# Rescheduling the modulation-weight blocks across the two-slot weight ring, with explicit slot and rank bookkeeping

A Trainium2 kernel in raw Bass, reviewed for correctness before it was run.

## The reference

~~~python
import math
import jax, jax.numpy as jnp
from jax import lax
import numpy as np
D_MODEL = 1024
BATCH = 1
SEQ = 512
DEPTH = 1
N_MOD = 6
GLA_HEADS = 4
GLA_DK = D_MODEL // 2
GLA_DV = D_MODEL
GLA_HEAD_K = GLA_DK // GLA_HEADS
GLA_HEAD_V = GLA_DV // GLA_HEADS
GLA_LOWRANK = 16
GLA_TAU = 16.0
GLA_CHUNK = 64
DIL_PATTERNS = ((128, 1), (512, 4), (2048, 16))
DIL_GROUPS = len(DIL_PATTERNS)
DIL_HEADS_PER_GROUP = 8
DIL_HEAD_DIM = 64
DIL_HEADS = DIL_GROUPS * DIL_HEADS_PER_GROUP
DIL_WIDTH = DIL_HEADS * DIL_HEAD_DIM
DIL_OUT = DIL_HEADS_PER_GROUP * DIL_HEAD_DIM
DIL_BLOCK = 128
REL_BUCKETS = 32
REL_MAX_DIST = 2048
IN_SPLITS = (GLA_DK, GLA_DK, GLA_DV, GLA_DV, GLA_LOWRANK, DIL_WIDTH, DIL_WIDTH, DIL_WIDTH, D_MODEL, D_MODEL)
IN_COLS = sum(IN_SPLITS)
MOE_GROUPS = 4
MOE_EXPERTS = 8
MOE_TOPK = 2
MOE_FF = D_MODEL // 2
LN_EPS = 1e-5
kernel_name = "hybrid_gla_dilated_attn_hmoe_deepnorm"
def layer_norm(x, g, b):
    xf = x.astype(jnp.float32)
    mu = jnp.mean(xf, -1, keepdims=True)
    var = jnp.mean(jnp.square(xf - mu), -1, keepdims=True)
    return ((xf - mu) * lax.rsqrt(var + LN_EPS) * g + b).astype(x.dtype)
def t5_bucket(dist):
    exact = REL_BUCKETS // 2
    d = jnp.maximum(dist, 1).astype(jnp.float32)
    large = exact + (jnp.log(d / exact) / math.log(REL_MAX_DIST / exact) * (REL_BUCKETS - exact)).astype(jnp.int32)
    large = jnp.minimum(large, REL_BUCKETS - 1)
    return jnp.where(dist < exact, dist, large)
def gla(q, k, v, r, lr, w_gate, b_gate, norm_g):
    B, S, _ = q.shape
    n = S // GLA_CHUNK
    log_a = jax.nn.log_sigmoid((lr @ w_gate + b_gate).astype(jnp.float32)) / GLA_TAU
    def chunks(t, hd):
        return t.reshape(B, n, GLA_CHUNK, GLA_HEADS, hd).transpose(1, 0, 3, 2, 4)
    qc = chunks(q * GLA_HEAD_K ** -0.5, GLA_HEAD_K)
    kc = chunks(k, GLA_HEAD_K)
    vc = chunks(v, GLA_HEAD_V)
    gc = chunks(log_a, GLA_HEAD_K)
    causal = jnp.tril(jnp.ones((GLA_CHUNK, GLA_CHUNK), bool))
    def step(state, inp):
        qi, ki, vi, gi = inp
        b = jnp.cumsum(gi, axis=-2)
        o_inter = jnp.einsum('bhck,bhkv->bhcv', qi * jnp.exp(b), state)
        diff = jnp.where(causal[:, :, None], b[:, :, :, None, :] - b[:, :, None, :, :], -jnp.inf)
        att = jnp.einsum('bhtk,bhtsk,bhsk->bhts', qi, jnp.exp(diff), ki)
        o_intra = jnp.einsum('bhts,bhsv->bhtv', att, vi)
        b_last = b[:, :, -1:, :]
        state = state * jnp.exp(b_last)[:, :, 0, :, None] + jnp.einsum('bhsk,bhsv->bhkv', ki * jnp.exp(b_last - b), vi)
        return state, o_inter + o_intra
    state0 = jnp.zeros((B, GLA_HEADS, GLA_HEAD_K, GLA_HEAD_V), jnp.float32)
    _, o = lax.scan(step, state0, (qc, kc, vc, gc))
    o = o.transpose(1, 0, 3, 2, 4).reshape(B, S, GLA_HEADS, GLA_HEAD_V)
    o = o * lax.rsqrt(jnp.mean(o * o, -1, keepdims=True) + LN_EPS) * norm_g.reshape(GLA_HEADS, GLA_HEAD_V)
    o = o * jax.nn.silu(r.astype(jnp.float32)).reshape(B, S, GLA_HEADS, GLA_HEAD_V)
    return o.reshape(B, S, GLA_DV).astype(q.dtype)
def dilated_group(q, k, v, bias_table, window, dilation):
    B, S, H, Dh = q.shape
    L = S // dilation
    nb = -(-L // DIL_BLOCK)
    Lp = nb * DIL_BLOCK
    def to_blocks(t):
        t = t.reshape(B, L, dilation, H, Dh).transpose(0, 2, 3, 1, 4)
        t = jnp.pad(t, ((0, 0), (0, 0), (0, 0), (0, Lp - L), (0, 0)))
        return t.reshape(B, dilation, H, nb, DIL_BLOCK, Dh)
    def with_prev(t):
        prev = jnp.pad(t, ((0, 0), (0, 0), (0, 0), (1, 0), (0, 0), (0, 0)))[:, :, :, :-1]
        return jnp.concatenate([prev, t], axis=-2)
    qb = to_blocks(q)
    kk = with_prev(to_blocks(k))
    vv = with_prev(to_blocks(v))
    s = jnp.einsum('brhnqe,brhnke->brhnqk', qb, kk).astype(jnp.float32) * Dh ** -0.5
    qi = jnp.arange(DIL_BLOCK)[:, None]
    kj = jnp.arange(2 * DIL_BLOCK)[None, :]
    m = qi + DIL_BLOCK - kj
    n_steps = window // dilation
    band = (m >= 0) & (m <= n_steps)
    key_pos = jnp.arange(nb)[:, None, None] * DIL_BLOCK - DIL_BLOCK + kj[None]
    valid = band[None] & (key_pos >= 0)
    bucket = t5_bucket(jnp.clip(m, 0, n_steps) * dilation)
    bias = jnp.transpose(bias_table[bucket], (2, 0, 1)).astype(jnp.float32)
    s = jnp.where(valid, s + bias[:, None], -jnp.inf)
    mx = jnp.max(s, axis=-1, keepdims=True)
    p = jnp.exp(s - mx)
    den = jnp.sum(p, axis=-1, keepdims=True)
    o = jnp.einsum('brhnqk,brhnke->brhnqe', p / den, vv)
    lse = (mx + jnp.log(den))[..., 0]
    o = o.reshape(B, dilation, H, Lp, Dh)[:, :, :, :L].transpose(0, 3, 1, 2, 4).reshape(B, S, H, Dh)
    lse = lse.reshape(B, dilation, H, Lp)[..., :L].transpose(0, 3, 1, 2).reshape(B, S, H)
    return o, lse
def dilated_attention(q, k, v, rel_bias):
    B, S = q.shape[:2]
    outs, lses = [], []
    for g, (window, dilation) in enumerate(DIL_PATTERNS):
        table = rel_bias[:, g * DIL_HEADS_PER_GROUP:(g + 1) * DIL_HEADS_PER_GROUP]
        o, lse = dilated_group(q[:, :, g], k[:, :, g], v[:, :, g], table, window, dilation)
        outs.append(o)
        lses.append(lse)
    wts = jax.nn.softmax(jnp.stack(lses), axis=0)
    out = jnp.einsum('gbsh,gbshe->bshe', wts, jnp.stack(outs))
    return out.reshape(B, S, DIL_OUT).astype(q.dtype)
def mixer_sublayer(u, w_in, w_gla_gate, b_gla_gate, gla_norm, w_proj_gla, w_proj_attn, w_out, rel_bias):
    B, S, _ = u.shape
    z = u @ w_in
    cuts = np.cumsum(IN_SPLITS)[:-1].tolist()
    qa, ka, va, ra, lra, qd, kd, vd, ga, gd = jnp.split(z, cuts, axis=-1)
    y_gla = gla(qa, ka, va, ra, lra, w_gla_gate, b_gla_gate, gla_norm)
    hs = (B, S, DIL_GROUPS, DIL_HEADS_PER_GROUP, DIL_HEAD_DIM)
    y_att = dilated_attention(qd.reshape(hs), kd.reshape(hs), vd.reshape(hs), rel_bias)
    merged = jax.nn.sigmoid(ga) * (y_gla @ w_proj_gla) + jax.nn.sigmoid(gd) * (y_att @ w_proj_attn)
    return merged @ w_out
def hier_moe(u, w_rg, b_rg, w_re, b_re, w_gate, w_up, w_down):
    B, S, D = u.shape
    xf = u.reshape(-1, D)
    N = xf.shape[0]
    g_logits = (xf @ w_rg + b_rg).astype(jnp.float32)
    g_prob = jax.nn.softmax(g_logits, -1)
    g_val, g_idx = lax.top_k(g_prob, 1)
    e_logits = (xf @ w_re + b_re).astype(jnp.float32).reshape(N, MOE_GROUPS, MOE_EXPERTS)
    e_in = jnp.take_along_axis(e_logits, g_idx[:, :, None], axis=1)[:, 0]
    top_v, top_i = lax.top_k(e_in, MOE_TOPK)
    top_w = jax.nn.softmax(top_v, -1)
    e_w = jnp.sum(jax.nn.one_hot(top_i, MOE_EXPERTS, dtype=jnp.float32) * top_w[..., None], axis=1)
    combine = jax.nn.one_hot(g_idx[:, 0], MOE_GROUPS, dtype=jnp.float32)[:, :, None] * (g_val * e_w)[:, None, :]
    out = jnp.zeros((N, D), jnp.float32)
    for g in range(MOE_GROUPS):
        h = jax.nn.silu(jnp.einsum('nd,edf->nef', xf, w_gate[g])) * jnp.einsum('nd,edf->nef', xf, w_up[g])
        out = out + jnp.einsum('nef,ne,efd->nd', h, combine[:, g], w_down[g])
    return out.reshape(B, S, D).astype(u.dtype)
def setup_inputs(seed: int = 0) -> dict:
    key = jax.random.key(seed)
    ks = jax.random.split(key, 24)
    beta = (8.0 * DEPTH) ** -0.25
    f32 = jnp.float32
    def nrm(k, shape, scale):
        return jax.random.normal(k, shape, f32) * scale
    starts = np.concatenate([[0], np.cumsum(IN_SPLITS)])
    col_scale = np.ones(IN_COLS, np.float32)
    col_scale[starts[2]:starts[3]] = beta
    col_scale[starts[7]:starts[8]] = beta
    Ld = DEPTH
    return {
        "x": nrm(ks[0], (BATCH, SEQ, D_MODEL), 1.0),
        "c": nrm(ks[1], (BATCH, D_MODEL), 1.0),
        "rel_bias": nrm(ks[2], (REL_BUCKETS, DIL_HEADS), 0.1),
        "w_ada": nrm(ks[3], (Ld, D_MODEL, N_MOD * D_MODEL), D_MODEL ** -0.5),
        "b_ada": nrm(ks[4], (Ld, N_MOD * D_MODEL), 0.02),
        "w_in": nrm(ks[5], (Ld, D_MODEL, IN_COLS), D_MODEL ** -0.5) * jnp.asarray(col_scale),
        "w_gla_gate": nrm(ks[6], (Ld, GLA_LOWRANK, GLA_DK), GLA_LOWRANK ** -0.5),
        "b_gla_gate": nrm(ks[7], (Ld, GLA_DK), 0.1),
        "gla_norm": 1.0 + nrm(ks[8], (Ld, GLA_DV), 0.02),
        "w_proj_gla": nrm(ks[9], (Ld, GLA_DV, D_MODEL), GLA_DV ** -0.5 * beta),
        "w_proj_attn": nrm(ks[10], (Ld, DIL_OUT, D_MODEL), DIL_OUT ** -0.5 * beta),
        "w_out": nrm(ks[11], (Ld, D_MODEL, D_MODEL), D_MODEL ** -0.5 * beta),
        "ln1_g": 1.0 + nrm(ks[12], (Ld, D_MODEL), 0.02),
        "ln1_b": nrm(ks[13], (Ld, D_MODEL), 0.02),
        "w_router_group": nrm(ks[14], (Ld, D_MODEL, MOE_GROUPS), D_MODEL ** -0.5),
        "b_router_group": nrm(ks[15], (Ld, MOE_GROUPS), 0.01),
        "w_router_expert": nrm(ks[16], (Ld, D_MODEL, MOE_GROUPS * MOE_EXPERTS), D_MODEL ** -0.5),
        "b_router_expert": nrm(ks[17], (Ld, MOE_GROUPS * MOE_EXPERTS), 0.01),
        "w_exp_gate": nrm(ks[18], (Ld, MOE_GROUPS, MOE_EXPERTS, D_MODEL, MOE_FF), D_MODEL ** -0.5),
        "w_exp_up": nrm(ks[19], (Ld, MOE_GROUPS, MOE_EXPERTS, D_MODEL, MOE_FF), D_MODEL ** -0.5 * beta),
        "w_exp_down": nrm(ks[20], (Ld, MOE_GROUPS, MOE_EXPERTS, MOE_FF, D_MODEL), MOE_FF ** -0.5 * beta),
        "ln2_g": 1.0 + nrm(ks[21], (Ld, D_MODEL), 0.02),
        "ln2_b": nrm(ks[22], (Ld, D_MODEL), 0.02),
    }
def reference(x, c, rel_bias, w_ada, b_ada, w_in, w_gla_gate, b_gla_gate, gla_norm, w_proj_gla, w_proj_attn,
              w_out, ln1_g, ln1_b, w_router_group, b_router_group, w_router_expert, b_router_expert,
              w_exp_gate, w_exp_up, w_exp_down, ln2_g, ln2_b):
    alpha = (2.0 * DEPTH) ** 0.25
    for l in range(DEPTH):
        mods = jax.nn.silu(c) @ w_ada[l] + b_ada[l]
        sh1, sc1, g1, sh2, sc2, g2 = [m[:, None, :] for m in jnp.split(mods, N_MOD, axis=-1)]
        u = x * (1.0 + sc1) + sh1
        y = mixer_sublayer(u, w_in[l], w_gla_gate[l], b_gla_gate[l], gla_norm[l], w_proj_gla[l],
                           w_proj_attn[l], w_out[l], rel_bias)
        x = layer_norm(alpha * x + g1 * y, ln1_g[l], ln1_b[l])
        u = x * (1.0 + sc2) + sh2
        y = hier_moe(u, w_router_group[l], b_router_group[l], w_router_expert[l], b_router_expert[l],
                     w_exp_gate[l], w_exp_up[l], w_exp_down[l])
        x = layer_norm(alpha * x + g2 * y, ln2_g[l], ln2_b[l])
    return x
_drawn_inputs = setup_inputs
def setup_inputs(seed=0):
    import zlib
    import numpy as np
    out = dict(_drawn_inputs(seed))
    spreads = {}
    factors = {'rel_bias': 106.578,
     'b_ada': 3.659,
     'b_gla_gate': 7.172,
     'gla_norm': 94.371,
     'b_router_group': 200.0,
     'b_router_expert': 32.228,
     'ln2_g': 20.763,
     'ln2_b': 21.341,
     'w_proj_attn': 2.899,
     'ln1_g': 2.69}
    for name, (base, spread) in spreads.items():
        noise = np.random.default_rng([zlib.crc32(name.encode()), seed]).standard_normal(out[name].shape)
        drawn = base * np.exp(spread * noise) if base else spread * noise
        out[name] = __import__('jax').numpy.asarray(drawn.astype(out[name].dtype))
    for name, factor in factors.items():
        out[name] = (out[name] * factor).astype(out[name].dtype)
    return out
~~~

## The kernel before

This version passed the check below.

Parts that the change does not touch are left out, as marked.

~~~python
import concourse.bass as bass
from concourse import mybir
from contextlib import ExitStack
import math
import numpy as np
P = 128
D = 1024
S = 512
KD = D // P
NT = S // P
N_MOD = 6
GH, GDK, GDV = 4, 128, 256
CHUNK, SUB = 64, 16
NCH, NSUB = S // CHUNK, CHUNK // SUB
LOWRANK, TAU = 16, 16.0
GROUPS, HPG, DH = 3, 8, 64
STEP = (1, 4, 4)
BUCKETS, MAX_DIST = 32, 2048
MASKED = -1.0e30
EPS = 1e-5
ALPHA = 2.0 ** 0.25
EG, EPG = 4, 8
NE = EG * EPG
FF = D // 2
C = 128
MAX_EXTRA = 8
NCHUNK = NE + MAX_EXTRA + 1
CLAMP = 40.0
QA, KA, VA, RA = 0, 512, 1024, 2048
LRA = 3072
QD = LRA + LOWRANK
KDL, VD = QD + 1536, QD + 3072
GA = VD + 1536
GD = GA + D
IDENT, ONES, TRI, GMASK, RESET, FIRST4, FIRST32, E128, J8, EVEN, TOKID, I32 = np.cumsum(
    [0, 128, 128, 128, 64, 512, 4, 32, 32, 8, 4, 4]).tolist()
NCONST = I32 + 32
JB = (384, 256, 256)
JOFF = (0, 384, 640)
NJ = 896
# ... lines 41 to 62 left out
def bias_selectors():
    sel = np.zeros((BUCKETS + 1, NJ), np.float32)
    for g, (first, last, unit, every) in enumerate(((255, 128, 1, 1), (127, 127, 4, 1), (127, 127, 4, 4))):
        for j in range(JB[g]):
            m = first - j
# ... lines 68 to 72 left out
def build(nc, x, c_col, rel_bias, w_ada, b_ada, w_in, w_gla_gate, b_gla, gla_norm, w_pg, w_pa, w_out,
          ln1_g, ln1_b, w_router, b_router, w_gate, w_up, w_down, ln2_g, ln2_b, const, bias_sel, out):
    f32, u32 = mybir.dt.float32, mybir.dt.uint32
    ALU, ACT, AX = mybir.AluOpType, mybir.ActivationFunctionType, mybir.AxisListType
    ctx = ExitStack()
    BASE = 16512
    def at(name, kb, shape, dt=f32):
        return nc.alloc_sbuf_tensor_at(name, shape, dt, offset=BASE + int(kb * 1024))
    def sem(name):
        return ctx.enter_context(nc.semaphore(name))
    def dram(name, shape, dt=f32):
        return nc.dram_tensor(name, shape, dt, kind="Internal").ap()
    uT = at("uT", 0, [P, KD, S])
    mT = at("mT", 0, [P, KD, S])
    ring = [at(f"ring{i}", 16 + 16 * i, [P, 8, 512]) for i in range(2)]
    qaT = at("qaT", 48, [P, GH, S])
    kaT = at("kaT", 56, [P, GH, S])
# ... lines 90 to 110 left out
    KI = at("KI", 152, [P, NCH, NSUB, CHUNK])
# ... lines 112 to 119 left out
    PT = [at(f"PT{i}", 152 + 12 * i, [P, 8, P]) for i in range(2)]
    OW = DH + 2
# ... lines 122 to 139 left out
    FD = FF // P
# ... lines 141 to 161 left out
    sm = at("sm", 206, [P, 192])
    csil, ccol = sm[:, 0:8], sm[:, 8:16]
    bgl = sm[:, 16:20]
    Dl = sm[:, 20:28]
# ... lines 166 to 180 left out
    ps = ctx.enter_context(nc.psum_tensor("ps", [P, 8, 512], f32))
    def bank(i):
        return ps[:, i, :]
    bvec_d = dram("bvec_d", [HPG, NJ])
    brep_d = [dram(f"brep_d{g}", [P, HPG * JB[g]]) for g in range(GROUPS)]
    att_d = [dram(f"att_d{g}", [S, HPG * OW]) for g in range(2)]
    u2_d = dram("u2_d", [S, D])
    x1_d = dram("x1_d", [S, D])
    ids_d = dram("ids_d", [NCHUNK * C, 1])
    y_d = dram("y_d", [(NCHUNK - 1) * C, D])
    def cols(w, c0, n=512):
        return w[:, c0:c0 + n].rearrange("(k p) n -> p k n", p=P)
    items = []
    def ada(b):
        items.append(("dve", cols(w_ada, 512 * b), ("ada", b)))
    def zblk(name, c0):
        items.append(("pe", cols(w_in, c0), (name, c0)))
    for b in range(4):
        ada(b)
    zblk("qa", QA), zblk("ka", KA)
    zblk("va", VA), zblk("va", VA + 512), zblk("ra", RA), zblk("ra", RA + 512)
    for g in range(GROUPS):
        zblk("qd", QD + 512 * g), zblk("kd", KDL + 512 * g), zblk("vd", VD + 512 * g)
    for n, c0 in enumerate((GA, GA + 512, GD, GD + 512)):
        zblk("ga" if n < 2 else "gd", c0)
        ada(4 + 2 * n), ada(5 + 2 * n)
    items.append(("pe", cols(w_pg, 0), ("pg", 0)))
    items.append(("pe", cols(w_pg, 512), ("pg", 512)))
    items.append(("pe", w_pa.rearrange("(k p) n -> p k n", p=P), ("pa", 0)))
    items.append(("pe", cols(w_out, 0), ("wo", 0)))
    items.append(("pe", cols(w_out, 512), ("wo", 512)))
    dve_rank = {}
    for n, it in enumerate(items):
        if it[0] == "dve":
            dve_rank[n] = len(dve_rank)
    ada_item = {it[2][1]: n for n, it in enumerate(items) if it[2][0] == "ada"}
    outs = [("uT", k, None) for k in range(KD)]
    steps = [("ada", b) for b in range(4)] + [("z", n) for n in range(KD)]
    def z(o):
        outs.append(o)
        steps.append(("z", len(outs) - 1))
    def block_outs(n, kind):
        return [(kind, q, n) for q in range(4)]
    queue = []
    for n, it in enumerate(items):
        if it[0] == "pe" and it[2][0] in ("qa", "ka", "va", "ra", "qd", "kd", "vd", "ga", "gd"):
            queue.append(block_outs(n, it[2][0]))
    gla_q, att_q, gate_q = queue[:6], queue[6:15], queue[15:]
    z(("lra", 0, None))
    for o in sum(gla_q, []):
        z(o)
    g0 = sum(att_q[0:3], [])
    for h in range(GH):
        z(("gp", h, None))
        steps.append(("gla_args", h))
        z(g0[3 * h]), z(g0[3 * h + 1])
        steps.append(("gla_kt", h))
        steps.append(("gla_kv", h))
        z(g0[3 * h + 2])
        steps.append(("gla_o", h))
    for k in range(KD):
        z(("yT", k, None))
    for g in range(2):
        zs = sum(att_q[3 * g + 3:3 * g + 6], [])
        for j in range(HPG):
            a = g * HPG + j
            if a and j == 0:
                steps.append(("PV", a - 1))
            steps.append(("S", a))
            z(zs.pop(0))
            steps.append(("T", a))
            if j:
                steps.append(("PV", a - 1))
            if j % 2:
                z(zs.pop(0))
    zs, aq = sum(gate_q, []), list(range(4, 12))
    for j in range(HPG):
        a = 2 * HPG + j
        if j == 0:
            steps.append(("PV", a - 1))
            z(zs.pop(0))
        steps.append(("S", a))
        if j:
            z(zs.pop(0))
        if j != 1:
            steps.append(("ada", aq.pop(0)))
        steps.append(("T", a))
        if j:
            steps.append(("PV", a - 1))
        z(zs.pop(0))
    steps.append(("PV", 3 * HPG - 1))
    steps.append(("ada", aq.pop(0)))
    pgn = [n for n, it in enumerate(items) if it[2][0] == "pg"]
    pan = [n for n, it in enumerate(items) if it[2][0] == "pa"][0]
    won = [n for n, it in enumerate(items) if it[2][0] == "wo"]
    for ct in range(KD):
        z(("pg", ct, pgn[ct // 4]))
    steps.append(("combine", 0))
    for t in range(4):
        z(("yattT", t, None))
    for ct in range(KD):
        z(("pa", ct, pan))
    steps.append(("xload", 0))
    for t in range(NT):
        for half in range(2):
            z(("wo", 2 * t + half, won[half]))
    LAST = {}
    for i, o in enumerate(outs):
        if o[2] is not None:
            LAST[o[2]] = i
    DVE_OUT = ("ra", "gp", "pg", "pa", "wo")
    def freed(i):
        e = outs[i][0] in DVE_OUT
        return e, sum((o[0] in DVE_OUT) == e for o in outs[:i + 1])
    ring_in = [sem(f"ring_in{i}") for i in range(2)]
    ring_dve = sem("ring_used_by_dve")
    small_in, x_load, gn_in, lraw_in, bpad_in = sem("small_in"), sem("x_load"), sem("gn_in"), sem("lraw_in"), [sem("bpad_in0"), sem("bpad_in1")]
    ada_sum, ada_ps, ada_out, bpad_use = sem("ada_sum"), sem("ada_ps"), sem("ada_out"), sem("bpad_used")
    csil_act, csil_rdy = sem("csil_act"), sem("csil_rdy")
    u_rdy = sem("u_rdy")
    out_rdy, out_act, out_dve, sig_rdy = sem("out_rdy"), sem("out_freed_act"), sem("out_freed_dve"), sem("sig_rdy")
    bias_ps, bvec_rdy, bvec_out, bias_in, bias_use = sem("bias_ps"), sem("bvec_rdy"), sem("bvec_out"), sem("bias_in"), sem("bias_used")
    bsel_in, brep_in = sem("bsel_in"), sem("brep_in")
    relb_one = sem("relb_one")
    gla_abs, gla_ln, gla_arg, gla_exp, gla_fac = sem("gla_abs"), sem("gla_ln"), sem("gla_arg"), sem("gla_exp"), sem("gla_fac")
    kt_ps, kt_sb, kv_ps, at_ps, st_sb, at_sb, o_ps, ssq_rdy, y_rdy = (sem(n) for n in (
        "kt_ps", "kt_sb", "kv_ps", "gatt_ps", "state_sb", "gatt_sb", "gla_o_ps", "ssq_rdy", "gla_y"))
    s_ps, s_sb, p_sb, pt_ps, pt_sb, pv_ps, og_rdy = (sem(n) for n in (
        "s_ps", "s_sb", "p_sb", "pt_ps", "pt_sb", "pv_ps", "og_rdy"))
    att_st = [sem("att_store0"), sem("att_store1")]
# ... lines 311 to 332 left out
    def wait(eng, s, v):
        if not isinstance(v, int) or v > 0:
            eng.wait_ge(s, v)
    def freed_wait(pe, i):
# ... lines 337 to 340 left out
        r = STEP[g]
        return v if r == 1 else v.rearrange("p (l r) -> p r l", r=r)
    def perm_out(v, g):
        r = STEP[g]
        return v if r == 1 else v.rearrange("p (r l) -> p r l", r=r)
    def token_tile(k, g, t):
        if g == 0:
            return uT[:, k, P * t:P * t + P]
        return uT[:, k, :].rearrange("p (l r) -> p r l", r=4)[:, t, :]
    def group_of(n):
        c0 = items[n][2][1]
        return (c0 - QD) % 1536 // 512
    def pair_count(eng):
        return eng.value_load(tab_u[0:1, NCHUNK:NCHUNK + 1], min_val=NE // 2, max_val=(NE + MAX_EXTRA) // 2)
    block = ctx.enter_context(nc.Block())
    @block.sync
    def _(sp):
        sp.dma_start(ccol, c_col).then_inc(small_in, 16)
        sp.dma_start(cst[:, :], const).then_inc(small_in, 16)
        sp.dma_start(bgl, b_gla).then_inc(small_in, 16)
        sp.dma_start(wgg[:, :], w_gla_gate).then_inc(small_in, 16)
        sp.dma_start(brt, b_router.unsqueeze(0).broadcast_to([P, EG + NE])).then_inc(small_in, 16)
        def item(n):
            if n >= 2:
                m = n - 2
                if items[m][0] == "dve":
                    sp.wait_ge(ring_dve, dve_rank[m] + 1)
                else:
                    sp.wait_ge(out_rdy, LAST[m] + 1)
            kind = items[n][2][0]
            dst = ring[n % 2][:, :, :]
            if kind == "pa":
                dst = dst.rearrange("p (k a) n -> p k (a n)", a=2)
            if kind == "ada":
                b = items[n][2][1]
                if b >= 2:
                    sp.wait_ge(bpad_use, b - 1)
                if b == 4:
                    sp.wait_ge(pv_ps, 2 * HPG)
                sp.wait_ge(zero_rdy, 1 if b < 4 else 2)
                sp.dma_start(bpad[b % 2][0:1, :], b_ada[:, 512 * b:512 * b + 512]).then_inc(bpad_in[b % 2], 16)
            sp.dma_start(dst, items[n][1]).then_inc(ring_in[n % 2], 16)
        n_items = len(items)
        for n in range(n_items):
            item(n)
            if n == 1:
                sp.dma_start(x_in[:, :, :], x.rearrange("(t p) d -> p t d", p=P)).then_inc(x_load, 16)
                sp.dma_start(lra_w[:, :, :], cols(w_in, LRA, LOWRANK)).then_inc(lraw_in, 16)
                sp.dma_start(gn_b[:, :], gla_norm.broadcast_to([P, D])).then_inc(gn_in, 16)
        def load(dst, w, e, done):
            src = w[e] if isinstance(e, int) else w[bass.ds(e, 1)].rearrange("e k n -> (e k) n")
            sp.dma_start(dst[:, :, :], src.rearrange("(k p) n -> p k n", p=P)).then_inc(done, 16)
        def load_up(e, c):
            v = w_up[e] if isinstance(e, int) else w_up[bass.ds(e, 1)].rearrange("e k n -> (e k) n")
            v = v.rearrange("(k p) n -> p k n", p=P)
            for h, used in enumerate((m_up0, m_up)):
                wait(sp, used, c)
                sp.dma_start(wu[:, 4 * h:4 * h + 4, :], v[:, 4 * h:4 * h + 4, :]).then_inc(wui[h], 16)
        def load_down(e, c):
            v = w_down[e] if isinstance(e, int) else w_down[bass.ds(e, 1)].rearrange("e k n -> (e k) n")
            v = v.rearrange("(k p) n -> p k n", p=P)
            for h, used in enumerate((m_y0, m_y)):
                wait(sp, used, c)
                sp.dma_start(wd[:, :, 512 * h:512 * h + 512], v[:, :, 512 * h:512 * h + 512]).then_inc(wdi[h], 16)
        sp.wait_ge(out_rdy, len(outs))
        load(wg[0], w_gate, 0, wgi[0])
        load_up(0, 0)
        sp.wait_ge(lg_ps, 1)
        sp.wait_ge(x1_st, 16 * NT)
        load_down(0, 0)
        load(wg[1], w_gate, 1, wgi[1])
        sp.wait_ge(m_gate, 1)
        load(wg[0], w_gate, 2, wgi[0])
        load_up(1, 1)
        load_down(1, 1)
        sp.wait_ge(tab_rdy, 1)
        with sp.Fori(1, pair_count(sp)) as i:
            for s in range(2):
                c = 2 * i + s
                e = sp.value_load(tab_u[0:1, bass.ds(c, 1)], min_val=0, max_val=NE - 1)
                e1 = sp.value_load(tab_u[0:1, bass.ds(c + 1, 1)], min_val=0, max_val=NE - 1)
                sp.wait_ge(m_gate, c)
                load(wg[1 - s], w_gate, e1, wgi[1 - s])
                load_up(e, c)
                load_down(e, c)
    @block.gpsimd
    def _(pool):
        def link(ins):
            own["pool"] += 1
            ins.then_inc(pool_own, 1)
            pool.wait_ge(pool_own, own["pool"])
        link(pool.memset(bpad[0][:, :], 0.0))
# ... lines 433 to 452 left out
        def load_bias(g):
# ... lines 454 to 457 left out
            n = JB[g] - P
            src = bass.AP(brep_d[g].tensor, P - 1, [[HPG * JB[g] - 1, P], [JB[g], HPG], [1, n]])
            pool.dma_start(bias[:, :, 0:n], src).then_inc(bias_in, 16)
        load_bias(0)
        load_bias(1)
# ... lines 463 to 478 left out
        pool.wait_ge(yatt_rdy, 1)
        pool.wait_ge(out_rdy, [i for i, o in enumerate(outs) if o[0] == "yattT"][-1] + 1)
        pool.dma_start(ln_g[:, :], ln1_g.broadcast_to([P, D])).then_inc(ln_in, 16)
        pool.dma_start(ln_b[:, :], ln1_b.broadcast_to([P, D])).then_inc(ln_in, 16)
        pool.wait_ge(out_rdy, [i for i, o in enumerate(outs) if o[0] == "pa"][-1] + 1)
        pool.dma_start(wr_sb[:, :, :], w_router.rearrange("(k p) n -> p k n", p=P)).then_inc(ln_in, 16)
        for t in range(NT):
# ... lines 486 to 520 left out
                                        bass.IndirectOffsetOnAxis(ap=slot_u[:, k * NT + t:k * NT + t + 1], axis=0)
                                        ).then_inc(fin_in[t % 2], 16)
    @block.tensor
    def _(pe):
        def tile_product(dst, lhs, rhs, n, done=None):
            for k in range(n):
                last = pe.matmul(dst, lhs(k), rhs(k), start=(k == 0), stop=(k == n - 1))
            if done is not None:
                last.then_inc(done, 1)
            return last
        pe.wait_ge(relb_one, 1)
        pe.wait_ge(bsel_in, 32)
        for g in range(GROUPS):
            dst = bank(2)[0:HPG, 0:JB[0]] if g == 0 else bank(3)[0:HPG, JOFF[g] - JOFF[1]:JOFF[g] - JOFF[1] + JB[g]]
            last = pe.matmul(dst, relb[:, HPG * g:HPG * g + HPG], bsel_sb[:, JOFF[g]:JOFF[g] + JB[g]],
                             start=True, stop=True)
        last.then_inc(bias_ps, 1)
        pe.wait_ge(small_in, 80)
        def out_step(i):
            kind, q, n = outs[i]
            dst = bank(i % 2)
            freed_wait(pe, i)
            if n is not None:
                pe.wait_ge(ring_in[n % 2], 16 * (n // 2 + 1))
            w = ring[n % 2] if n is not None else None
            qc = slice(P * q, P * q + P)
            if kind == "uT":
                pe.wait_ge(u_rdy, NT)
                for t in range(NT):
                    last = pe.transpose(dst[:, P * t:P * t + P], u_nat[:, t, P * q:P * q + P], ident)
            elif kind == "yT":
                pe.wait_ge(y_rdy, GH)
                for t in range(NT):
                    last = pe.transpose(dst[:, P * t:P * t + P], va[:, t, P * q:P * q + P], ident)
            elif kind == "yattT":
                pe.wait_ge(yatt_rdy, 1)
                yv = yatt[:, :, :, :].rearrange("p t h e -> p t (h e)")
                for t in range(NT):
                    last = pe.transpose(dst[:, P * t:P * t + P], yv[:, t, P * q:P * q + P], ident)
            elif kind == "lra":
                pe.wait_ge(lraw_in, 16)
                pe.wait_ge(out_act, KD)
                last = tile_product(dst[0:LOWRANK, :], lambda k: lra_w[:, k, :], lambda k: uT[:, k, :], KD)
            elif kind == "gp":
                pe.wait_ge(out_act, freed([j for j, o in enumerate(outs) if o[0] == "lra"][0])[1])
                last = pe.matmul(dst, wgg[:, qc], lraT[:, :], start=True, stop=True)
            elif kind in ("qa", "ka", "qd", "kd", "ga", "gd"):
                last = tile_product(dst, lambda k: w[:, k, qc], lambda k: uT[:, k, :], KD)
            elif kind in ("va", "ra"):
                last = tile_product(dst, lambda k: uT[:, k, qc], lambda k: w[:, k, :], KD)
            elif kind == "vd":
                g = group_of(n)
                last = tile_product(dst, lambda k: token_tile(k, g, q), lambda k: w[:, k, :], KD)
            elif kind == "pg":
                if q == 0:
                    pe.wait_ge(out_act, freed(max(j for j, o in enumerate(outs) if o[0] == "yT"))[1])
                qq = slice(P * (q % 4), P * (q % 4) + P)
                last = tile_product(dst, lambda k: w[:, k, qq], lambda k: yglaT[:, k, :], KD)
            elif kind == "pa":
                if q == 0:
                    pe.wait_ge(out_act, freed(max(j for j, o in enumerate(outs) if o[0] == "yattT"))[1])
                wv = w[:, :, :].rearrange("p (k a) n -> p k (a n)", a=2)
                last = tile_product(dst, lambda k: wv[:, k, qc], lambda k: yattT[:, k, :], 4)
            else:
                t = q // 2
                if q == 0:
                    pe.wait_ge(out_dve, freed(max(j for j, o in enumerate(outs) if o[0] == "pa"))[1])
                last = tile_product(dst, lambda k: mT[:, k, P * t:P * t + P], lambda k: w[:, k, :], KD)
            last.then_inc(out_rdy, 1)
        for kind, a in steps:
            if kind == "ada":
                pe.wait_ge(ada_sum, a + 1)
                if a >= 2:
                    pe.wait_ge(ada_out, a - 1)
                if a == 4:
                    pe.wait_ge(y_rdy, GH)
                if a >= 1:
                    pe.wait_ge(ada_out, a)
                pe.matmul(bank(7), ones, acc[a % 2][:, :], start=True, stop=True).then_inc(ada_ps, 1)
            elif kind == "z":
# ... lines 601 to 608 left out
            elif kind == "gla_kv":
                if a == 0:
                    pe.wait_ge(bvec_rdy, 1)
                    pe.wait_ge(out_act, freed(max(j for j, o in enumerate(outs) if o[0] == "va"))[1])
                for c in range(NCH):
                    p0 = CHUNK * (c % 2)
# ... lines 615 to 638 left out
            elif kind == "S":
# ... lines 640 to 644 left out
                if j == 0:
                    last_v = max(i for i, o in enumerate(outs) if o[0] == "vd" and group_of(o[2]) == g)
                    pe.wait_ge(out_act, freed(last_v)[1])
                f, p0 = j // 2, DH * (j % 2)
# ... lines 649 to 674 left out
            elif kind == "PV":
# ... lines 676 to 682 left out
                for t in range(NT):
# ... lines 684 to 687 left out
                    last = pe.matmul(dst, PT[a % 2][:, m, :], v[:, t, DH * j:DH * j + DH],
                                     start=not (g == 0 and t), stop=True)
                last.then_inc(pv_ps, 1)
        for k in range(KD):
# ... lines 692 to 719 left out
        def split_product(dst, a_hi, a_lo, w_hi, w_lo, n, done, half_done=None):
            for k in range(n):
                pe.matmul(dst, a_hi[:, k, :], w_hi(k), start=(k == 0), stop=False)
                pe.matmul(dst, a_hi[:, k, :], w_lo(k), start=False, stop=False)
                last = pe.matmul(dst, a_lo[:, k, :], w_hi(k), start=False, stop=(k == n - 1))
                if half_done is not None and k == n // 2 - 1:
                    last.then_inc(half_done, 1)
            last.then_inc(done, 1)
# ... lines 728 to 754 left out
    def _(act):
        def link(ins):
            own["act"] += 1
            ins.then_inc(act_own, 1)
            act.wait_ge(act_own, own["act"])
        act.wait_ge(small_in, 80)
        act.activation(csil, ccol, ACT.Sigmoid).then_inc(csil_act, 1)
        act.wait_ge(bias_ps, 1)
        act.copy(bvec_sb[:, 0:JB[0]], bank(2)[0:HPG, 0:JB[0]])
        link(act.copy(bvec_sb[:, JB[0]:NJ], bank(3)[0:HPG, 0:NJ - JB[0]]))
        act.sem_inc(bvec_rdy, 1)
        def evac(i):
            kind, q, n = outs[i]
            src = bank(i % 2)
            if kind in DVE_OUT and kind != "ra":
                return
            act.wait_ge(out_rdy, i + 1)
            if kind == "ra":
                m = sum(o[0] == "ra" for o in outs[:i])
                if m == 0:
                    act.wait_ge(bvec_out, 16)
                if m:
                    act.wait_ge(out_dve, freed([j for j, o in enumerate(outs) if o[0] == "ra"][m - 1])[1])
                act.activation(sig_t[:, :], src, ACT.Sigmoid).then_inc(sig_rdy, 1)
                return
            if kind == "uT":
                last = act.copy(uT[:, q, :], src)
            elif kind == "yT":
                last = act.copy(yglaT[:, q, :], src)
            elif kind == "yattT":
                last = act.copy(yattT[:, q, :], src)
            elif kind == "lra":
                last = act.copy(lraT[:, :], src[0:LOWRANK, :])
            elif kind == "qa":
                last = act.mul(qaT[:, q, :], src, GDK ** -0.5)
            elif kind == "ka":
                last = act.copy(kaT[:, q, :], src)
            elif kind == "va":
                c0 = items[n][2][1] - VA
                last = act.copy(va[:, q, c0:c0 + 512], src)
            elif kind in ("qd", "kd", "vd"):
                g = group_of(n)
# ... lines 797 to 800 left out
                if kind == "vd":
                    last = act.copy(vg[g % 2][:, q, :], src)
                else:
                    dst = (qg if kind == "qd" else kg)[g % 2][:, q, :]
                    last = act.copy(perm_out(dst, g), perm_in(src, g))
            else:
                c0 = (items[n][2][1] - (GA if kind == "ga" else GD)) // P
                last = act.activation((sga if kind == "ga" else sgd)[:, c0 + q, :], src, ACT.Sigmoid)
            last.then_inc(out_act, 1)
        for kind, a in steps:
            if kind == "z":
                evac(a)
# ... lines 813 to 868 left out
        def w_split(raw, hi, arrived, n, used, m, by_columns=False):
            for h, (a, b) in enumerate(zip(halves(raw, by_columns), halves(hi, by_columns))):
                act.wait_ge(arrived[h], n)
                wait(act, used[h], m)
                act.copy(b, a).then_inc(m_hi, 1)
        def y_store(c, s, before):
            act.wait_ge(m_y, c + 1)
            wait(act, y_st[s], 16 * before)
            act.copy(yb[s][:, 0:512], bank(5)).then_inc(m_ya, 1)
            act.copy(yb[s][:, 512:D], bank(6)).then_inc(m_ya, 1)
            act.wait_ge(m_ya, 2 * c + 2)
            act.dma_start(y_d[bass.ds(c * C, C), :], yb[s][:, :]).then_inc(y_st[s], 16)
        def chunk(i, s, stored):
            c = 2 * i + s
            w_split(wu, wu_hi, wui, 16 * (c + 1), (m_up0, m_up), c)
            if not isinstance(i, int) or c > 0:
                y_store(c - 1, 1 - s, stored)
            act.wait_ge(m_gate, c + 1)
# ... lines 887 to 905 left out
        y_store(2 * last_pair + 1, 1, last_pair)
        act.dma_start(ln2gb[:, 0, :], ln2_g.broadcast_to([P, D])).then_inc(ln2_in, 16)
        act.dma_start(ln2gb[:, 1, :], ln2_b.broadcast_to([P, D])).then_inc(ln2_in, 16)
        for t in range(NT):
            act.wait_ge(fin_rdy, t + 1)
            act.dma_start(out[P * t:P * t + P, :], r2[t % 2][:, :]).then_inc(out_st[t % 2], 16)
        for s in range(2):
            act.wait_ge(out_st[s], 16 * NT // 2)
    @block.vector
    def _(dve):
        def link(ins):
            own["dve"] += 1
            ins.then_inc(dve_own, 1)
            dve.wait_ge(dve_own, own["dve"])
        def bc(ap, axis, n):
            v = ap.unsqueeze(axis)
            shape = list(v.shape)
            shape[axis] = n
            return v.broadcast_to(shape)
        dve.wait_ge(csil_act, 1)
        link(dve.tensor_tensor(csil, csil, ccol, ALU.mult))
        def ada_sum_up(b):
            n = ada_item[b]
            dve.wait_ge(ring_in[n % 2], 16 * (n // 2 + 1))
            dve.wait_ge(bpad_in[b % 2], 16 * (b // 2 + 1))
            if b >= 2:
                dve.wait_ge(ada_ps, b - 1)
            a = acc[b % 2]
            for k in range(KD):
                ins = dve.scalar_tensor_tensor(out=a[:, :], in0=ring[n % 2][:, k, :], scalar=csil[:, k:k + 1],
                                               in1=(bpad[b % 2] if k == 0 else a)[:, :], op0=ALU.mult, op1=ALU.add)
                if k == 0:
                    ins.then_inc(bpad_use, 1)
                    dve.wait_ge(bpad_use, b + 1)
                elif k < KD - 1:
                    link(ins)
                else:
                    ins.then_inc(ada_sum, 1)
                    dve.wait_ge(ada_sum, b + 1)
            dve.sem_inc(ring_dve, 1)
        def ada_move(b):
            dve.wait_ge(ada_ps, b + 1)
            mod, half = b // 2, slice(512 * (b % 2), 512 * (b % 2) + 512)
            dst = mods_a[:, mod, half] if mod < 2 else mods[:, mod - 2, half]
            add = 1.0 if mod in (1, 4) else 0.0
            dve.tensor_scalar(dst, bank(7), add, None, ALU.add).then_inc(ada_out, 1)
        def evac(i):
            kind, q, n = outs[i]
            src = bank(i % 2)
            if kind not in DVE_OUT or kind == "gp":
                return
            dve.wait_ge(out_rdy, i + 1)
            if kind == "ra":
                m = sum(o[0] == "ra" for o in outs[:i])
                if m == 0:
                    dve.wait_ge(gn_in, 16)
                c0 = items[n][2][1] - RA
                dve.wait_ge(sig_rdy, m + 1)
                d = sr[:, q, c0:c0 + 512]
                link(dve.tensor_tensor(d, src, sig_t[:, :], ALU.mult))
                link(dve.tensor_tensor(d, d, gn_b[:, c0:c0 + 512], ALU.mult))
                dve.sem_inc(out_dve, 1)
            elif kind == "pg":
                if q == 0:
                    dve.wait_ge(out_act, freed(max(j for j, o in enumerate(outs) if o[0] == "gd"))[1])
                dve.tensor_tensor(mT[:, q, :], src, sga[:, q, :], ALU.mult).then_inc(out_dve, 1)
            elif kind == "pa":
                link(dve.tensor_tensor(sgd[:, q, :], src, sgd[:, q, :], ALU.mult))
                link(dve.tensor_tensor(mT[:, q, :], mT[:, q, :], sgd[:, q, :], ALU.add))
                dve.sem_inc(out_dve, 1)
            else:
                t, half = q // 2, q % 2
                hs = slice(512 * half, 512 * half + 512)
                if q == 0:
                    dve.wait_ge(x1_in, 16)
                    dve.wait_ge(ada_out, 12)
                    dve.wait_ge(ln_in, 48)
                link(dve.tensor_tensor(lnt[0][:, hs], src, mods[:, 0, hs], ALU.mult))
                link(dve.scalar_tensor_tensor(out=x1[:, t, hs], in0=x1[:, t, hs], scalar=ALPHA, in1=lnt[0][:, hs],
                                              op0=ALU.mult, op1=ALU.add))
                dve.sem_inc(out_dve, 1)
                if half:
                    norm_rows(x1[:, t, :], ln_g[:, :], ln_b[:, :])
                    link(dve.tensor_tensor(u2[:, t, :], x1[:, t, :], mods[:, 2, :], ALU.mult))
                    dve.tensor_tensor(u2[:, t, :], u2[:, t, :], mods[:, 1, :], ALU.add).then_inc(u2_rdy, 1)
        def rsqrt(r, v, t):
            link(dve.tensor_scalar(r.bitcast(u32), v.bitcast(u32), -0.5, float(0x5F3759DF), ALU.mult, ALU.add))
            for _ in range(4):
                link(dve.scalar_tensor_tensor(out=t, in0=r, scalar=-0.5, in1=r, op0=ALU.mult, op1=ALU.mult))
                link(dve.tensor_tensor(t, t, v, ALU.mult))
                link(dve.scalar_tensor_tensor(out=r, in0=t, scalar=1.5, in1=r, op0=ALU.add, op1=ALU.mult))
        def norm_rows(v, g, b):
            dve.bn_stats(bnst[:, 0:6], v[:, 0:512])
            link(dve.bn_stats(bnst[:, 6:12], v[:, 512:1024]))
            link(dve.bn_aggr(bnag, bnst))
            link(dve.tensor_scalar(bnag[:, 1:2], bnag[:, 1:2], EPS, None, ALU.add))
            rsqrt(lrs, bnag[:, 1:2], rs_t[:, 0:1])
            link(dve.tensor_scalar(v, v, bnag[:, 0:1], lrs, ALU.subtract, ALU.mult))
            link(dve.tensor_tensor(v, v, g, ALU.mult))
# ... lines 1005 to 1009 left out
        ada_move(3)
        dve.wait_ge(ada_out, 4)
        dve.wait_ge(x_load, 16)
        for t in range(NT):
# ... lines 1014 to 1018 left out
        for kind, a in steps[4:]:
            if kind == "z":
                evac(a)
            elif kind == "gla_args":
                gp = [i for i, o in enumerate(outs) if o[0] == "gp" and o[1] == a][0]
                dve.wait_ge(out_rdy, gp + 1)
                if a == 0:
                    dve.wait_ge(bvec_out, 16)
                    dve.wait_ge(y_zero, 16)
                    dve.wait_ge(out_act, freed(max(j for j, o in enumerate(outs) if o[0] == "ka"))[1])
                if a:
                    dve.wait_ge(o_ps, a)
# ... lines 1031 to 1055 left out
            elif kind == "gla_kv":
# ... lines 1057 to 1061 left out
                for c in range(1, NCH - 1):
                    ins = dve.scalar_tensor_tensor(out=St[:, c + 1, :], in0=St[:, c, :], scalar=Dl[:, c:c + 1],
                                                   in1=kv_bank(c),
                                                   op0=ALU.mult, op1=ALU.add)
                    if c < NCH - 2:
                        link(ins)
                ins.then_inc(st_sb, 1)
            elif kind == "gla_o":
                dve.wait_ge(ssq_rdy, a + 1)
                link(dve.tensor_scalar(ssq, ssq, 1.0 / GDV, EPS, ALU.mult, ALU.add))
                rsqrt(rstd, ssq, rs_t)
                for t in range(NT):
                    ins = dve.scalar_tensor_tensor(out=va[:, t, GDV * a:GDV * a + GDV],
                                                   in0=ps[:, 6 + t // 2, GDV * (t % 2):GDV * (t % 2) + GDV],
                                                   scalar=rstd[:, t:t + 1], in1=sr[:, t, GDV * a:GDV * a + GDV],
                                                   op0=ALU.mult, op1=ALU.mult)
                ins.then_inc(y_rdy, 1)
            elif kind == "S":
                g, j = a // HPG, a % HPG
# ... lines 1081 to 1102 left out
            elif kind == "T":
# ... lines 1104 to 1110 left out
                else:
                    dve.tensor_copy(PT[a % 2][:, 0:4, :], bank(4).rearrange("p (m k) -> p m k", k=P)).then_inc(pt_sb, 1)
            elif kind == "ada":
                if a == 4:
                    dve.wait_ge(zero_rdy, 2)
                ada_sum_up(a)
                ada_move(a)
            elif kind == "combine":
                dve.wait_ge(att_ld, 32)
                dve.wait_ge(og_rdy, 3 * HPG)
                O = [Og[0], O1, O2]
# ... lines 1122 to 1124 left out
                for g in range(3):
                    ins = dve.tensor_tensor(cmb[:, g, :], f[g][:, :, DH], cmb[:, 3, :], ALU.subtract)
                ins.then_inc(cm_m, 1)
                dve.wait_ge(cm_e, 1)
                for g in range(3):
# ... lines 1130 to 1148 left out
        gsum, v1, v2, w1, w2 = (rt_w[:, n:n + 4] for n in (20, 24, 28, 36, 40))
        def first_max(v, onehot, vmax, rank, n, scratch):
            link(dve.tensor_reduce(vmax, v, AX.X, ALU.max))
            link(dve.tensor_tensor(scratch, v, bc(vmax, 2, n), ALU.is_equal))
            link(dve.tensor_tensor(scratch, scratch, bc(rank, 1, NT), ALU.mult))
            link(dve.tensor_reduce(red, scratch, AX.X, ALU.max))
            link(dve.tensor_tensor(onehot, scratch, bc(red, 2, n), ALU.is_equal))
# ... lines 1156 to 1194 left out
        link(dve.tensor_tensor(tmp, tmp, rk, ALU.add))
        for k, m in enumerate((m1, m2)):
            link(dve.tensor_tensor(el, tmp, m, ALU.mult))
            link(dve.tensor_reduce(rt_w[:, 48 + 4 * k:52 + 4 * k], el, AX.X, ALU.add))
# ... lines 1199 to 1264 left out
def kernel(x, c, rel_bias, w_ada, b_ada, w_in, w_gla_gate, b_gla_gate, gla_norm, w_proj_gla, w_proj_attn,
           w_out, ln1_g, ln1_b, w_router_group, b_router_group, w_router_expert, b_router_expert,
           w_exp_gate, w_exp_up, w_exp_down, ln2_g, ln2_b):
    import concourse.bacc as bacc
# ... lines 1269 to 1271 left out
    feeds = [
        a(x[0]), a(np.asarray(c).reshape(KD, P).T), a(rel_bias), a(w_ada[0]), a(b_ada), a(w_in[0]), a(w_gla_gate[0]),
        a(np.asarray(b_gla_gate).reshape(GH, GDK).T), a(gla_norm), a(w_proj_gla[0]), a(w_proj_attn[0]), a(w_out[0]),
        a(ln1_g), a(ln1_b),
        a(np.concatenate([np.asarray(w_router_group[0]), np.asarray(w_router_expert[0])], axis=1)),
# ... lines 1277 to 1282 left out
    for n, v in enumerate(feeds):
        arrays[f"in{n}"] = v
        args.append(nc.dram_tensor(f"in{n}", v.shape, mybir.dt.from_np(v.dtype), kind="ExternalInput").ap())
    out = nc.dram_tensor("out", (S, D), mybir.dt.float32, kind="ExternalOutput").ap()
# ... lines 1287 to 1290 left out
~~~

## The change

The eight late blocks of the modulation product were consumed during the last attention group. This version spreads them over the gate, `pg`, `pa` and `wo` phases, with the last two after `wo`, so that weight loads and vector work overlap the matmuls more evenly. The ring no longer alternates by parity. Each item gets a `slot`, a `rank` for its arrival count and a `before` naming the item it displaces, and the waits are derived from these. The first LayerNorm then needs only ten modulation blocks, and the MoE weight loads also wait for the vector engine's last ring read.

~~~diff
--- before.py
+++ after.py
@@ -200,16 +200,26 @@
     zblk("qa", QA), zblk("ka", KA)
     zblk("va", VA), zblk("va", VA + 512), zblk("ra", RA), zblk("ra", RA + 512)
     for g in range(GROUPS):
         zblk("qd", QD + 512 * g), zblk("kd", KDL + 512 * g), zblk("vd", VD + 512 * g)
-    for n, c0 in enumerate((GA, GA + 512, GD, GD + 512)):
-        zblk("ga" if n < 2 else "gd", c0)
-        ada(4 + 2 * n), ada(5 + 2 * n)
-    items.append(("pe", cols(w_pg, 0), ("pg", 0)))
-    items.append(("pe", cols(w_pg, 512), ("pg", 512)))
-    items.append(("pe", w_pa.rearrange("(k p) n -> p k n", p=P), ("pa", 0)))
-    items.append(("pe", cols(w_out, 0), ("wo", 0)))
-    items.append(("pe", cols(w_out, 512), ("wo", 512)))
+    def wide(name, src, c0=0):
+        items.append(("pe", src, (name, c0)))
+    zblk("ga", GA), zblk("ga", GA + 512)
+    ada(4), zblk("gd", GD)
+    ada(5), zblk("gd", GD + 512)
+    ada(6), wide("pg", cols(w_pg, 0), 0)
+    ada(7), wide("pg", cols(w_pg, 512), 512)
+    ada(8), wide("pa", w_pa.rearrange("(k p) n -> p k n", p=P))
+    ada(9), wide("wo", cols(w_out, 0), 0)
+    wide("wo", cols(w_out, 512), 512)
+    ada(10), ada(11)
+    slot, rank, before = {}, {}, {}
+    first_gate = [n for n, it in enumerate(items) if it[2][0] == "ga"][0]
+    tail = (0, 1, 0, 0, 1, 1, 0, 0, 1, 1, 0, 0, 1, 1, 0, 1, 0)
+    for n in range(len(items)):
+        slot[n] = n % 2 if n < first_gate else (first_gate + tail[n - first_gate]) % 2
+        same = [m for m in range(n) if slot[m] == slot[n]]
+        rank[n], before[n] = len(same), same[-1] if same else None
     dve_rank = {}
     for n, it in enumerate(items):
         if it[0] == "dve":
             dve_rank[n] = len(dve_rank)
@@ -252,39 +262,42 @@
             if j:
                 steps.append(("PV", a - 1))
             if j % 2:
                 z(zs.pop(0))
-    zs, aq = sum(gate_q, []), list(range(4, 12))
+    zs = sum(gate_q, [])
     for j in range(HPG):
         a = 2 * HPG + j
         if j == 0:
             steps.append(("PV", a - 1))
             z(zs.pop(0))
         steps.append(("S", a))
         if j:
             z(zs.pop(0))
-        if j != 1:
-            steps.append(("ada", aq.pop(0)))
         steps.append(("T", a))
         if j:
             steps.append(("PV", a - 1))
         z(zs.pop(0))
+        if j in (2, 4, 6):
+            steps.append(("ada", 3 + j // 2))
     steps.append(("PV", 3 * HPG - 1))
-    steps.append(("ada", aq.pop(0)))
     pgn = [n for n, it in enumerate(items) if it[2][0] == "pg"]
     pan = [n for n, it in enumerate(items) if it[2][0] == "pa"][0]
     won = [n for n, it in enumerate(items) if it[2][0] == "wo"]
     for ct in range(KD):
         z(("pg", ct, pgn[ct // 4]))
+        if ct in (1, 6):
+            steps.append(("ada", 7 if ct == 1 else 8))
     steps.append(("combine", 0))
     for t in range(4):
         z(("yattT", t, None))
     for ct in range(KD):
         z(("pa", ct, pan))
-    steps.append(("xload", 0))
+        if ct == 1:
+            steps.append(("ada", 9))
     for t in range(NT):
         for half in range(2):
             z(("wo", 2 * t + half, won[half]))
+    steps.append(("ada", 10)), steps.append(("ada", 11))
     LAST = {}
     for i, o in enumerate(outs):
         if o[2] is not None:
             LAST[o[2]] = i
@@ -360,16 +373,16 @@
         sp.dma_start(bgl, b_gla).then_inc(small_in, 16)
         sp.dma_start(wgg[:, :], w_gla_gate).then_inc(small_in, 16)
         sp.dma_start(brt, b_router.unsqueeze(0).broadcast_to([P, EG + NE])).then_inc(small_in, 16)
         def item(n):
-            if n >= 2:
-                m = n - 2
+            if before[n] is not None:
+                m = before[n]
                 if items[m][0] == "dve":
                     sp.wait_ge(ring_dve, dve_rank[m] + 1)
                 else:
                     sp.wait_ge(out_rdy, LAST[m] + 1)
             kind = items[n][2][0]
-            dst = ring[n % 2][:, :, :]
+            dst = ring[slot[n]][:, :, :]
             if kind == "pa":
                 dst = dst.rearrange("p (k a) n -> p k (a n)", a=2)
             if kind == "ada":
                 b = items[n][2][1]
@@ -378,9 +391,9 @@
                 if b == 4:
                     sp.wait_ge(pv_ps, 2 * HPG)
                 sp.wait_ge(zero_rdy, 1 if b < 4 else 2)
                 sp.dma_start(bpad[b % 2][0:1, :], b_ada[:, 512 * b:512 * b + 512]).then_inc(bpad_in[b % 2], 16)
-            sp.dma_start(dst, items[n][1]).then_inc(ring_in[n % 2], 16)
+            sp.dma_start(dst, items[n][1]).then_inc(ring_in[slot[n]], 16)
         n_items = len(items)
         for n in range(n_items):
             item(n)
             if n == 1:
@@ -402,8 +415,9 @@
             for h, used in enumerate((m_y0, m_y)):
                 wait(sp, used, c)
                 sp.dma_start(wd[:, :, 512 * h:512 * h + 512], v[:, :, 512 * h:512 * h + 512]).then_inc(wdi[h], 16)
         sp.wait_ge(out_rdy, len(outs))
+        sp.wait_ge(ring_dve, 2 * N_MOD)
         load(wg[0], w_gate, 0, wgi[0])
         load_up(0, 0)
         sp.wait_ge(lg_ps, 1)
         sp.wait_ge(x1_st, 16 * NT)
@@ -540,10 +554,10 @@
             kind, q, n = outs[i]
             dst = bank(i % 2)
             freed_wait(pe, i)
             if n is not None:
-                pe.wait_ge(ring_in[n % 2], 16 * (n // 2 + 1))
-            w = ring[n % 2] if n is not None else None
+                pe.wait_ge(ring_in[slot[n]], 16 * (rank[n] + 1))
+            w = ring[slot[n]] if n is not None else None
             qc = slice(P * q, P * q + P)
             if kind == "uT":
                 pe.wait_ge(u_rdy, NT)
                 for t in range(NT):
@@ -925,15 +939,15 @@
         dve.wait_ge(csil_act, 1)
         link(dve.tensor_tensor(csil, csil, ccol, ALU.mult))
         def ada_sum_up(b):
             n = ada_item[b]
-            dve.wait_ge(ring_in[n % 2], 16 * (n // 2 + 1))
+            dve.wait_ge(ring_in[slot[n]], 16 * (rank[n] + 1))
             dve.wait_ge(bpad_in[b % 2], 16 * (b // 2 + 1))
             if b >= 2:
                 dve.wait_ge(ada_ps, b - 1)
             a = acc[b % 2]
             for k in range(KD):
-                ins = dve.scalar_tensor_tensor(out=a[:, :], in0=ring[n % 2][:, k, :], scalar=csil[:, k:k + 1],
+                ins = dve.scalar_tensor_tensor(out=a[:, :], in0=ring[slot[n]][:, k, :], scalar=csil[:, k:k + 1],
                                                in1=(bpad[b % 2] if k == 0 else a)[:, :], op0=ALU.mult, op1=ALU.add)
                 if k == 0:
                     ins.then_inc(bpad_use, 1)
                     dve.wait_ge(bpad_use, b + 1)
@@ -977,9 +991,9 @@
                 t, half = q // 2, q % 2
                 hs = slice(512 * half, 512 * half + 512)
                 if q == 0:
                     dve.wait_ge(x1_in, 16)
-                    dve.wait_ge(ada_out, 12)
+                    dve.wait_ge(ada_out, 10)
                     dve.wait_ge(ln_in, 48)
                 link(dve.tensor_tensor(lnt[0][:, hs], src, mods[:, 0, hs], ALU.mult))
                 link(dve.scalar_tensor_tensor(out=x1[:, t, hs], in0=x1[:, t, hs], scalar=ALPHA, in1=lnt[0][:, hs],
                                               op0=ALU.mult, op1=ALU.add))
~~~

## The check

The check is the build for the chip, then a run in the instruction-level simulator with its race detector on. The run must end, and the outputs must be finite and agree with the reference within bounds. The ways it can end:

A. it passes
B. a data race: two accesses to the same memory (SBUF, PSUM or DRAM) that nothing orders, a PSUM bank conflict among them
C. a semaphore race: a wait that different increments can meet, or an increment or clear that is not ordered with a wait and can change what the wait sees
D. deadlock or hang: instructions wait on each other for ever, whether the build finds the cycle, the simulator stops, or the run times out
E. NaN or inf turns up in an output or on the way
F. wrong values: finite, but they differ from the reference by more than the check allows
G. a read of memory that was never written or still holds another tile's data, or an access out of bounds
H. the build refuses the kernel: no space, an operand or instruction that the hardware rules do not allow, or a check of the builder such as low-precision accumulation
I. the chip stops the program with an error

## The review, before the run

**Ring slots and counts.** There are 36 items, `first_gate` is 19, and `tail` has the 17 entries needed for items 19 to 35. The slots come out as follows:
- Slot 1: ga0(19), ada4(21), gd0(22), ada6(25), pg0(26), ada8(29), pa(30), wo1(33), ada11(35), with ranks 9 to 17.
- Slot 0: ga1(20), ada5(23), gd1(24), ada7(27), pg1(28), ada9(31), wo0(32), ada10(34), with ranks 10 to 17.

Below item 19 the rank equals `n // 2`, so the old counts are unchanged. Each load waits for `before[n]`, so one slot never has two DMAs in flight on one `ring_in`. The value `16 * (rank[n] + 1)` is therefore unambiguous. The producer, both consumers and the data address all use `slot[n]`.

**Deadlock over the ring.** SP issues in item order, so every wait must be met by an earlier step:
- ada4 needs gate out z3 and runs after z5. gd0 needs `ring_dve` 5 and is first used at z8.
- ada5 needs z7 and runs after z9. gd1 needs `ring_dve` 6 and is used at z12.
- ada6 needs z11 and runs after z13. pg0 needs `ring_dve` 7.
- ada7 needs z15 and runs after pg 1. pg1 needs `ring_dve` 8 and is used at pg 4.
- ada8 needs pg 3 and runs after pg 6. pa needs `ring_dve` 9.
- ada9 needs pg 7 and runs after pa 1. wo0 needs `ring_dve` 10, and wo1 needs pa 7.
- ada10 needs wo 6, ada11 needs wo 7, and both steps follow the last `wo`.

No cycle is found. The order of `outs` is unchanged, so the `bank(i % 2)` mapping and the `freed` counts are unchanged.

**acc, bpad, bank 7.** `acc` reuse is held by `dve.wait_ge(ada_ps, b - 1)`, the bias row by `bpad_use`, and bank 7 by `pe.wait_ge(ada_out, a)`. All count blocks in order, and blocks are still consumed 0 to 11. The `pg`, `pa` and `wo` outputs use banks 0 and 1, so bank 7 is disjoint from them.

**Modulation values.** `wo` reads `mods[:, 0..2]`, which are blocks 4 to 9, so `ada_out` 10 suffices. Blocks 8 and 9 still get the added 1.0. `mods[:, 3]` is needed only at the end. Many linked vector instructions follow `ada_move(11)`, and the file already relies on in-order completion, as with its paired `bn_stats`.

**MoE loads over the ring.** `out_rdy` alone no longer covers ada10 and ada11. The new `sp.wait_ge(ring_dve, 2 * N_MOD)` counts exactly 12. It does not cover the PE read of `acc[1]` for ada11, but that matters only if `wg[0]` or `wu` overlaps `acc`. Their early load suggests that at least one of them sits on the ring.

**Least trust.** Three points rest on lines not shown.
1. `bpad` and `acc` now live through combine and `wo`. `zero_rdy` 2 shows that `bpad` shares space with earlier buffers. If `O1`, `x1`, `u2`, `lnt` or `ln_g` overlaps either, the result is a race or lost zero rows. Formerly `yatt_rdy` came after ada11 in vector order, and now it does not.
2. After the steps, PE no longer has an implied wait for `ada_move(11)`, which reads bank 7. If the `u2` transposes or the router logits use bank 7, they collide. The Trainium skill's PSUM page treats two engines on one bank and quadrant as an error.
3. `steps.append(("xload", 0))` is removed while `dve.wait_ge(x1_in, 16)` stays. If a hidden handler for that step issues the `x1` load, the vector engine hangs. No shown line handles it, and no allocation or handler changed, so a dead step is the likelier reading.

The added ring wait and the lowered `ada_out` count suggest that lifetimes were considered, and everything visible closes.

Numerics and shapes are unchanged: same operands, same order of accumulation.

Chances: A 0.55, B 0.19, C 0.01, D 0.15, E 0.01, F 0.06, G 0.01, H 0.01, I 0.01.

Forecast: A

## The result

The version passed the check.

## An earlier try

An earlier version of this change deadlocked:

~~~text
DeadlockException: Deadlock detected!
simulate(): machine quiescent with 58 timeline(s) still parked — deadlock:
  core 0 I-1014: parked on DeviceAcquire { device: Engine { engine: PE, component: WAIT_STAGE }, role: OTHER, parts: DeviceParts { mask: 65535, mode: 0 } }
  core 0 I-1014: parked on SemWait { wait: SyncWait { sync_type: semaphore, id: 101, ant_name: Some("ring_in1"), wait_mode: sem_ge_imm, wait_value: Some(112), wait_reg: None }, receive_overhead_ns: 29 }
  core 0 I-1015: parked on DeviceAcquire { device: Engine { engine: PE, component: WAIT_STAGE }, role: OTHER, parts: DeviceParts { mask: 65535, mode: 0 } }
  core 0 I-1016: parked on DeviceAcquire { device: Engine { engine: PE, component: WAIT_STAGE }, role: OTHER, parts: DeviceParts { mask: 65535, mode: 0 } }
  core 0 I-1017: parked on DeviceAcquire { device: Engine { engine: PE, component: WAIT_STAGE }, role: OTHER, parts: DeviceParts { mask: 65535, mode: 0 } }
  core 0 I-1018: parked on DeviceAcquire { device: Engine { engine: PE, component: WAIT_STAGE }, role: OTHER, parts: DeviceParts { mask: 65535, mode: 0 } }
[cut]
~~~

From that version to this one:

~~~diff
--- before.py
+++ after.py
@@ -234,41 +234,40 @@
     queue = []
     for n, it in enumerate(items):
         if it[0] == "pe" and it[2][0] in ("qa", "ka", "va", "ra", "qd", "kd", "vd", "ga", "gd"):
             queue.append(block_outs(n, it[2][0]))
     gla_q, att_q, gate_q = queue[:6], queue[6:15], queue[15:]
     z(("lra", 0, None))
     for o in sum(gla_q, []):
         z(o)
     g0 = sum(att_q[0:3], [])
-    early = sum(att_q[3:6], [])
     for h in range(GH):
         z(("gp", h, None))
         steps.append(("gla_args", h))
-        z(g0[3 * h]), z(g0[3 * h + 1]), z(g0[3 * h + 2])
+        z(g0[3 * h]), z(g0[3 * h + 1])
         steps.append(("gla_kt", h))
         steps.append(("gla_kv", h))
-        z(early.pop(0))
+        z(g0[3 * h + 2])
         steps.append(("gla_o", h))
     for k in range(KD):
         z(("yT", k, None))
     for g in range(2):
-        zs = early if g == 0 else sum(att_q[6:9], [])
+        zs = sum(att_q[3 * g + 3:3 * g + 6], [])
         for j in range(HPG):
             a = g * HPG + j
             if a and j == 0:
                 steps.append(("PV", a - 1))
             steps.append(("S", a))
             z(zs.pop(0))
             steps.append(("T", a))
             if j:
                 steps.append(("PV", a - 1))
-            if j % 2 and zs and g:
+            if j % 2:
                 z(zs.pop(0))
     zs = sum(gate_q, [])
     for j in range(HPG):
         a = 2 * HPG + j
         if j == 0:
             steps.append(("PV", a - 1))
             z(zs.pop(0))
         steps.append(("S", a))
         if j:
~~~

## Which parts matter

Each of these was run through the same check:

- the change without its part at lines 364 to 382 (from `if n >= 2:`) of the kernel before: gave wrong values ("output 0 (1, 512, 1024): relative error 1.302e+00 (under 2e-2 is asked for); farthest at (0, 323, 340): -118.77291107177734 for 176.3594207763672")
- the change without its part at lines 406 to 545 (from `load(wg[0], w_gate, 0, wgi[0])`) of the kernel before: failed with a data race ("RaceCondition: Single-core race (core 0) / WRITE(ring0_51) without proper synchronization with prior op READ(ring0_51) which is PE instruction #1165, but this WRITE is only synchronized with PE instructions through #1160. The current op is SDMA packets on HWDGE queue of SP (qSPDynamicHW) engines 0,1,2,3,4,5,6,7,8,9,10,11,12,13,14,15 (#38 on engine 0). / Prior Instruction I-2105 :  PE Matmult wait:S[ring_in0]>=192 out=[dt.float32@ps_set:[[4096, 128], [1, 512]]] in=[dt.float32@uT_49_set:[[4096, 128], [1, 512]], dt.float32@ring0_51_set+128:[[4096, 128], [1,")
- the change without its part at lines 929 to 981 (from `dve.wait_ge(ring_in[n % 2], 16 * (n // 2 + 1))`) of the kernel before: failed with a data race ("RaceCondition: Single-core race (core 0) / WRITE(ring0_51) without proper synchronization with prior op WRITE(ring0_51) that updates ring_in0 to 192, but this WRITE only waited on ring_in0 >= 176. Both are SDMA packets (numbered per (queue, engine) ring, over the whole run, in the order their producers registered them): prior is packets on HWDGE queue of SP (qSPDynamicHW) engines 0,1,2,3,4,5,6,7,8,9,10,11,12,13,14,15 (#37 on engine 0); current is packets on HWDGE queue of SP (qSPDynamicHW) engines 0,1,2,3,4,5,6,7,8,9,10,11,12,13,14,15 (#38 on engine 0): ")

## Why

**The ring needs load, read and wait to agree on the slot.** The change replaces `n % 2` by `slot[n]` and `n // 2` by `rank[n]`. From `tail`, parity and slot differ for items 22, 23, 26, 27, 30 and 31 (gd0, ada5, pg0, ada7, pa, ada9). The runs with one part left out test each side.

- SP's side back on parity gave wrong values, relative error 1.302. By the code, gd0 then lands in ring 0 and ada5 in ring 1. PE waits for 192 on `ring_in1`, which ada5's load supplies, and multiplies by ada5's weights. The two items of a pair swap places, so the counts still come out and only the numbers show it.
- PE's side back on parity gave a race on ring 0. The quoted matmul waits for `ring_in0` >= 192. By `16 * (n // 2 + 1)` with an even `n`, that is item 22, read from a slot that now holds ada5. The write that follows ada5 there waits only for the vector engine's release, so PE's reads are not covered.
- The vector engine's side back on parity gave two unordered writes of ring 0. ada5 is item 23 with rank 11 in slot 0, so its load brings `ring_in0` to 192. The parity wait looks at `ring_in1` instead. `ring_dve` can therefore rise before ada5's load has landed, and SP may reload the slot. The tool says that the later write "only waited on ring_in0 >= 176".

**Order of consumption.** SP issues items in order, and item n waits for `before[n]`. Every release must therefore precede, in PE's steps, the first read of that item and of every later item. In the new order it does: ada4 needs z3 and runs after z5, ada5 needs z7 and runs after z9, ada6 needs z11 and runs after z13. In the same way ada9 needs the last `pg` and runs after the second `pa`, and ada10 and ada11 need the last two `wo`.

**The earlier try broke exactly this, in an earlier phase.** PE was parked on `ring_in1` at 112, which is 16 × 7: rank 6 in slot 1, item 13, the qd block of group 1. That version put `z(early.pop(0))` in the GLA loop, so head 0 reads item 13. SP must first load item 12, which waits for item 10's last output, `g0[3]`, in head 1. Item 13 itself waits for item 11's last output, `g0[7]`, in head 2. Both come after the step at which PE was parked, so PE waited for its own later work. The log is cut before SP's own wait; that half comes from the code. The present version starts group 1 only after all of `g0`.

**Lowered count.** Blocks 4 to 9 fill `mods[:, 0..2]`, so `dve.wait_ge(ada_out, 10)` covers what the `wo` outputs read. A wait for 12 would stop the vector engine on increments that its own later steps make. That slip was not run alone: the run that kept 12 hit the ring race first.

**End of the ring.** `sp.wait_ge(ring_dve, 2 * N_MOD)` waits for all 12 modulation blocks. Without it, `out_rdy` alone no longer covers ada10 and ada11. It was not run alone: the run that removed it also restored PE's parity.

**Not settled by the shown lines.** The addresses of `bpad`, `acc` and `wg`, the later uses of bank 7, and what issues the `x1` load are left out. The pass with the race detector on shows that no conflict and no hang arose, not which line prevents them.

## On a chip

The shown code no longer waits for `ada_out` 12, so the order between block 11's write of `mods[:, 3]` and the later read of it on the same engine rests on the waits of the linked vector instructions in between. The Trainium skill's page "VectorE: DVE Perf Modes" measured stale same-engine reads where no wait stands between two consecutive instructions, and none with one instruction in between. Nothing shown was run on a chip.

## The review in hindsight

The forecast was right. The deciding step was the section "Deadlock over the ring", which listed the release that each late load waits for, in most cases beside the step that first uses the item, down to "ada10 needs wo 6, ada11 needs wo 7". The earlier try shows a hang that this test would have found. The slot and rank table was also right, and the values 112 and 192 in the tool messages fit it.

One real gap: "so `ada_out` 10 suffices" treats the lower count as harmless. It is required, because ada10 and ada11 now follow the `wo` outputs in the vector engine's own steps, so the old 12 would have waited for itself. The three points under "Least trust" rested on lines left out, and the pass closed them without showing how.

## What to carry to other kernels

When ring items stop alternating, change the load address, the read address, the arrival semaphore and its count, and the release wait together on every engine. A side left behind can show up as a race, or as a clean run with wrong numbers when two items merely swap slots. When work is moved earlier in a step list, check that the loads it needs, and all loads queued before them on the same in-order issuer, are released by steps that come before it.
